# A change to a kernel

A Trainium2 kernel in raw Bass. Each change is traced through the code before it is run; then its result is given, and at the end why.

## The inputs

From the reference program:

~~~python
D_MODEL = 1024
BATCH = 1
SEQ = 256
DEPTH = 1
CHUNK = 64
Q_BLOCK = 128
TOKEN_BLOCK = 128
EPS = 1e-6
SB_HEADS = 8
SB_HEAD_DIM = 64
SB_WIDTH = SB_HEADS * SB_HEAD_DIM
MLA_HEADS = 8
MLA_NOPE_DIM = 64
MLA_ROPE_DIM = 32
MLA_QK_DIM = MLA_NOPE_DIM + MLA_ROPE_DIM
MLA_V_DIM = 64
MLA_Q_RANK = 384
MLA_KV_RANK = 256
MLA_WIDTH = MLA_HEADS * MLA_V_DIM
ROPE_THETA = 10000.0
MIX_WIDTH = SB_WIDTH + MLA_WIDTH
IN_SPLITS = (SB_WIDTH, 2 * SB_WIDTH, 3 * SB_WIDTH,
             3 * SB_WIDTH + MLA_Q_RANK,
             3 * SB_WIDTH + MLA_Q_RANK + MLA_KV_RANK)
IN_PROJ_WIDTH = 3 * SB_WIDTH + MLA_Q_RANK + MLA_KV_RANK + MLA_ROPE_DIM
PEER_HEADS = 8
PEER_N_KEYS = 128
PEER_N_EXPERTS = PEER_N_KEYS * PEER_N_KEYS
PEER_KEY_DIM = 256
PEER_HALF_DIM = PEER_KEY_DIM // 2
PEER_TOPK = 16
DEPTH_2 = 2
GRID_W = 64
CTX_LEN = 256
FOURIER_WIDTH = D_MODEL // 4
FOURIER_GROUPS = 4
FOURIER_GROUP_DIM = FOURIER_WIDTH // FOURIER_GROUPS
DIFF_WIDTH = D_MODEL - FOURIER_WIDTH
def setup_inputs(seed=0):
    out = dict(first_inputs(seed))
    for name, value in second_inputs(seed + 1).items():
        if name != "x":
            out[name + "_2"] = value
    return out
def setup_inputs(seed=0):
    import zlib
    import numpy as np
    out = dict(_drawn_inputs(seed))
    spreads = {}
    factors = {'cq_norm': 5.559,
     'ckv_norm': 3.715,
     'q_norm': 4.879,
     'k_norm': 4.94,
     'sb_out_norm': 4.996,
     'mla_out_norm': 5.003,
     'ffn_norm': 8.0,
     'peer_w_q': 4.932,
     'peer_sub_keys': 4.917,
     'peer_u': 5.431,
     'peer_v': 4.919,
     'mix_norm_g_2': 2.792,
     'ev_lambda_q2_2': 8.0,
     'ev_lambda_k2_2': 8.0,
     'ev_subln_g_2': 25.98,
     'od_pw1_b_2': 43.292,
     'od_dw_b_2': 34.499,
     'od_ln_g_2': 91.336,
     'od_ln_b_2': 200.0,
     'od_pw2_b_2': 156.907,
     'ada_b_2': 3.474,
     'ffn_norm_g_2': 8.0,
     'ev_lambda_q1_2': 6.025,
     'ev_lambda_k1_2': 3.77}
    for name, (base, spread) in spreads.items():
        noise = np.random.default_rng([zlib.crc32(name.encode()), seed]).standard_normal(out[name].shape)
        drawn = base * np.exp(spread * noise) if base else spread * noise
        out[name] = __import__('jax').numpy.asarray(drawn.astype(out[name].dtype))
    for name, factor in factors.items():
        out[name] = (out[name] * factor).astype(out[name].dtype)
    return out
~~~

## The kernel

This version passes the check below. Parts that the changes do not touch are left out, as marked.

~~~python
from contextlib import ExitStack
import numpy as np
import concourse.bass as bass
from concourse import mybir
ALU = mybir.AluOpType
ACT = mybir.ActivationFunctionType
F32 = mybir.dt.float32
F32R = mybir.dt.float32r
I32 = mybir.dt.int32
U32 = mybir.dt.uint32
AX = mybir.AxisListType
P = 128
T = 256
# ... lines 14 to 21 left out
NKEY, TOPK, PH = 128, 16, 8
J = 128
UT = J // 2
# ... lines 25 to 28 left out
CONV = 31
PADL = CONV // 2
PE_CONV = (3, 4, 5, 6, 7)
TAPG = -(-CONV // 4)
# ... lines 33 to 37 left out
NB = 4
LAMBDA_INIT = 0.2
FF_PEEL, FF_UNROLL, FF_LOOPS = 3, 4, 4
GB = 4
ROUND = 12582912.0
ADA_U = 32
IN_ORDER = (6, 7, 8, 0, 1, 2, 3, 4, 5)
def plan_tiles():
# ... lines 46 to 48 left out
    t += [("u", c) for c in range(J)]
    t += [("v", c) for c in range(J)]
# ... lines 51 to 53 left out
    for layer in range(2):
# ... lines 55 to 83 left out
def plan_groups():
# ... lines 85 to 105 left out
    g += [("uw", c) for c in range(UT, J)]
    g += [("g", c) for c in range(T // GB)]
# ... lines 108 to 124 left out
TILES = plan_tiles()
GROUPS = plan_groups()
TILE_NO = {name: n for n, name in enumerate(TILES)}
GROUP_NO = {name: n for n, name in enumerate(GROUPS)}
assert len(TILE_NO) == len(TILES) and len(GROUP_NO) == len(GROUPS)
IN_BANK = (5, 6, 9)
BY_LOGS = 6
NORM_CHUNKS = (8, 3, 2, 4, 4, 8, 8, 8, 8, 8, 8, 8, 8)
def squares_before(k):
    return sum((n + 1) // 2 for n in NORM_CHUNKS[:k])
BY_POOL = ("in", "pq", "u", "ek", "ev", "eq", "ef", "pw1", "a", "b")
# ... lines 136 to 143 stand in the diff
    return sum(by_pool(t) for t in TILES[:n])
def dve_no(n):
    return split_no(n) - pool_no(n)
def at(it, per, value, n):
    v = value(n)
    return v if it is None else it * (value(n + per) - v) + v
LAST_TILE = {("u", c): TILE_NO["u", 2 * c + 1] for c in range(UT // 2)}
LAST_TILE |= {("uw", c): TILE_NO["u", c] for c in range(UT, J)}
LAST_TILE |= {(k, c): TILE_NO[k, 2 * c + 1] for k, n in (("in", 9), ("pq", 8), ("pw1", 8)) for c in range(n)}
# ... lines 153 to 156 left out
LAST_TILE |= {("vs", q): TILE_NO["v", J - 1] for q in range(4)}
# ... lines 158 to 165 left out
PARAMS = [("attn_norm", 8), ("cq_norm", 3), ("ckv_norm", 2), ("sb_out_norm", 4), ("mla_out_norm", 4),
          ("ffn_norm", 8), ("ada_b", 96), ("mix_norm_g", 16), ("ffn_norm_g", 16), ("subln", 1),
          ("pw1_b", 16), ("dw_w", PE_CONV[0] * CONV), ("dw_p", len(PE_CONV) * TAPG * 4), ("dw_b", 8), ("ln_g", 8), ("ln_b", 8), ("pw2_b", 8),
          ("final_g", 8), ("cc", 16), ("lambdas", 4), ("q_norm", 96), ("k_norm", 96), ("fw", 128)]
CONSTS = [("ident", 128), ("iota", 128), ("ntri", 128), ("nones", 128),
          ("mask", ATT), ("invf", 16), ("eye32", 32)]
CONSTS2 = [("cos", T), ("sin", T), ("dc", 128), ("ds", 128), ("ct", 2 * T), ("nst", 2 * T)]
# ... lines 173 to 178 left out
def build(nc, d):
    with ExitStack() as ctx:
# ... lines 181 to 186 left out
        arena = sb("arena", [P, J * T])
# ... lines 188 to 195 left out
        fgh, fgl = (nc.alloc_sbuf_tensor_at(name, [P, 2, T], F32R, offset=arena_at + 4 * (J * T - n * 2 * T))
# ... lines 197 to 207 left out
        rT = sb("rT", [P, 4, T])
# ... lines 209 to 215 left out
        acc_all = ctx.enter_context(nc.psum_tensor("acc_all", [P, 2048], F32))
        acc = [acc_all[:, 512 * i:512 * (i + 1)] for i in range(4)]
# ... lines 218 to 222 left out
        ident, iota = con("ident"), con("iota")
        ntri, nones, mask = con("ntri"), con("nones"), con("mask")
        def cut(spec, base=0):
# ... lines 226 to 229 left out
            assert at <= J * T, at
# ... lines 231 to 256 left out
        a2 = cut([("qT", 4096), ("sc", 4096), ("cand", 2048), ("oh", 2048)], base=J * T // 2)
# ... lines 258 to 261 left out
        a2r = cut([("s", 256), ("iu", 256), ("i", 256), ("b", 128), ("bu", 128), ("ab", 256), ("au", 256),
                   ("out", TB * 384)], base=J * T // 2 + 12288)
# ... lines 264 to 269 left out
        oneA = sq[:, 0:2 * GB * P].rearrange("p (b g n) -> p b g n", b=2, g=GB)
        oneB = sq[:, 1024:1024 + 2 * GB * P].rearrange("p (b g n) -> p b g n", b=2, g=GB)
# ... lines 272 to 357 left out
        rows_by_dve, rows_by_act, rows_by_pool = sem("rows_by_dve"), sem("rows_by_act"), sem("rows_by_pool")
        distances = sem("distances")
        ada_used = sem("ada_used")
# ... lines 361 to 386 left out
        def used(eng, n, it=None, per=0):
            eng.wait_ge(tile_used, at(it, per, split_no, n + 1))
        def split_high(n, it=None, per=0):
# ... lines 390 to 395 left out
        def split_low(eng, n, it=None, per=0):
            q = split_no(n)
            eng.wait_ge(high_ready, at(it, per, split_no, n) + 1)
            if q >= 2:
                eng.wait_ge(tile_used, at(it, per, split_no, n) - 1)
            mine = low_by_pool if by_pool(TILES[n]) else low_by_dve
            eng.tensor_tensor(wl[:, q % 2, :], ring[:, n % NS, :], wh[:, q % 2, :], ALU.subtract)\
                .then_inc(mine, 1)
        def low_ready(eng, n, it=None, per=0):
            if by_pool(TILES[n]):
# ... lines 406 to 408 left out
        def is_split(n):
            return n < len(TILES) and TILES[n][0] in BY_POOL + BY_DVE
# ... lines 411 to 425 left out
        def up_no(layer, f, it=None):
# ... lines 427 to 433 left out
            def do(self, ins):
                ins.then_inc(self.s, 1)
                self.n += 1
                self.eng.wait_ge(self.s, self.n)
        def over_ff(eng, step):
            for f in range(FF_PEEL):
                step(f)
            with eng.Fori(0, FF_LOOPS) as it:
                for i in range(FF_UNROLL):
                    step(FF_PEEL + i, it)
            for f in range(FF_PEEL + FF_UNROLL * FF_LOOPS, NF):
# ... lines 445 to 448 left out
        def _(sp):
# ... lines 450 to 453 left out
            def released(n, it=None, per=0):
                kind, c = TILES[n][0:2]
                if is_split(n):
                    low_ready(sp, n, it, per)
                elif kind == "sk":
                    full(sp, ("ss", 1, 2 * c + 1))
                elif kind == "wo" and c < 4:
                    sp.wait_ge(wo_first, c + 1)
                elif kind == "wo":
                    full(sp, ("wo", c - 4))
                else:
                    full(sp, (kind, c // 2))
            def load(n, it=None, per=0):
                name = TILES[n]
# ... lines 468 to 486 left out
            def load_ada(m, it=None):
                if m >= 2:
                    sp.wait_ge(ada_used, m - 1 if it is None else it * 2 + (m - 1))
# ... lines 490 to 497 left out
            while n < len(TILES):
                kind = TILES[n][0]
# ... lines 500 to 504 left out
                if kind == "u" and TILES[n][1] == NS:
# ... lines 506 to 510 left out
                elif kind == "u" and TILES[n][1] == UT:
                    load_both(n, 0)
                    with sp.Fori(0, UT // NS - 1) as it:
                        load_both(n + NS, 2, it)
                    n += UT
                elif kind == "v" and TILES[n][1] == NS:
                    full(sp, ("g", T // GB - 1))
                    load_ada(ADA_U)
                    load_ada(ADA_U + 1)
                    count = J // NS - 1
                    with sp.Fori(0, count) as it:
                        load_both(n, ADA_U + 2, it)
                    n += NS * count
                elif kind == "a" and TILES[n][2] == FF_PEEL:
                    with sp.Fori(0, FF_LOOPS) as it:
                        for i in range(3 * FF_UNROLL):
                            load(n + i, it, 3 * FF_UNROLL)
                    n += 3 * FF_UNROLL * FF_LOOPS
                else:
                    load(n)
                    n += 1
            for q in range(4):
                sp.wait_ge(final, q + 1)
                sp.dma_start(d["out"][:, 2 * q:2 * q + 2, :], h[:, 2 * q:2 * q + 2, :]).then_inc(out_stored, 16)
            sp.wait_ge(out_stored, 64)
        @block.tensor
        def _(pe):
# ... lines 538 to 585 left out
            def features(ps, kind, c, src, chunks=(0, 1), ready=None):
                for m in chunks:
                    w = w8(tile(kind, 2 * c + m))
# ... lines 589 to 619 left out
            def split_features(kind, c, groups, turn=None, chunks=(0, 1)):
                banks = [(bank(name), parts) for name, parts in groups]
                for m in chunks:
                    split_product(TILE_NO[kind, 2 * c + m],
# ... lines 624 to 626 left out
            def split_tokens(tiles, width, blocks):
                at_k, starts = 0, range(0)
                for n in tiles:
                    per = SLOT // width
                    if n == tiles[0]:
                        first = {}
                        for q, (out, bank_no, parts, tb) in enumerate(blocks):
                            first.setdefault(bank_no, q * per)
                        starts = first.values()
# ... lines 636 to 653 left out
            def spread(bank_no, last=None):
                for k in range(4):
                    last = mm(acc[bank_no][:, k * P:(k + 1) * P],
                              csil[:, 4 * (bank_no % 2) + k, bank_no // 2:bank_no // 2 + 1].broadcast_to([P, P]), ident,
                              start=True, stop=True)
                return last
            def keep_busy(n):
                for _ in range(n):
                    mm(acc[3][:, 0:P], ones, ones, start=True, stop=True)
# ... lines 663 to 721 left out
            for i, new, one, two_, three, four in attention_rounds():
# ... lines 723 to 747 left out
                if three is not None:
# ... lines 749 to 754 left out
                    outputs(acc[1], lambda tb: sbv[:, tb, 64 * three:64 * three + 64], two["pa"][:, three % 2, :], three)\
                        .then_inc(o_done, 1)
                if four is not None:
# ... lines 758 to 760 left out
                    outputs(acc[3], lambda tb: vt[:, tb, four, :], two["PT"][:, four % 2, :], four).then_inc(mo_done, 1)
            norm(3, 4)
            norm(4, 4)
            def output_half(ps, n, k0):
                w = tile("wo", n).rearrange("p (k n) -> p k n", k=4)
                for m in range(2):
                    for k in range(4):
                        last = mm(ps[:, m * T:(m + 1) * T], w[:, k, m * P:(m + 1) * P], mixed[:, k0 + k, :],
                                  start=(k0 + m + k == 0), stop=(k0 + k == 7), skip_group_check=True)
# ... lines 770 to 830 left out
            for c in range(T // GB):
                ps = bank(("g", c))
                pe.wait_ge(rows_by_dve, c + 1)
                pe.wait_ge(rows_by_act, c + 1)
                pe.wait_ge(rows_by_pool, c + 1)
                for g in range(GB):
                    last = mm(ps[:, g * P:(g + 1) * P], oneA[:, c % 2, g, :], oneB[:, c % 2, g, :], start=True, stop=True)
# ... lines 838 to 840 left out
            def expert_out(it=None, first=False):
                for j in range(KC):
# ... lines 843 to 853 left out
                    products(hh, wh, start=first and j == 0)
# ... lines 855 to 857 left out
            expert_out(first=True)
            with pe.Fori(1, J // KC) as it:
# ... lines 860 to 870 left out
            for m in range(4):
                raw_product(TILE_NO["eq", m], acc[m], T + 2, sums=6 if m == 0 else None, turn=1)
# ... lines 873 to 878 left out
            k0 = bank(("k", 0))
            keys_of(k0, 0, h_parts, False)
            pe.wait_ge(late_loaded, 32)
            drained(pe, ("f", 0))
            for tb in range(TB):
                ps = bank(("fy", tb))
                for n, m in enumerate(("dc", "ds")):
# ... lines 886 to 889 left out
            fills(keys_of(k0, 1, h_parts, False), ("k", 0))
# ... lines 891 to 916 left out
            split_tokens([TILE_NO["ev", 2 + m] for m in range(4)], 512,
                         [(acc[2 * s + tb][:, :], (s, tb), parts, tb) for s, parts in enumerate((hc_parts, h_parts))
                          for tb in range(TB)])
            pe.wait_ge(rotated, 2)
            for what, i in diff_order():
# ... lines 922 to 927 left out
                elif what == "aT":
# ... lines 929 to 933 left out
                    for s in range(4):
                        last = nc.tensor.transpose(acc[i % 2][:, s * P:(s + 1) * P], E01[0][i % 3][:, s * P:(s + 1) * P], ident)
                    last.then_inc(aT_made, 1)
                elif what == "o2":
# ... lines 938 to 940 left out
                    for s in range(4):
                        last = mm(acc[2][:, 0:T], vall[:, s, i * VD:(i + 1) * VD], aT[i % 2][:, s, :],
                                  start=(s == 0), stop=(s == 3), skip_group_check=True)
                    last.then_inc(o2_made, 1)
                else:
                    pe.wait_ge(o2_moved, i + 1)
                    for tb in range(TB):
                        n = 2 * (2 * i + tb)
                        last = mm(acc[3][:, n:n + 2], osq[:, i, tb * P:(tb + 1) * P], ones[:, 0:2], start=True, stop=True,
# ... lines 950 to 961 left out
            def ffn(layer):
# ... lines 963 to 971 left out
                def down(f, it):
                    q = NF * layer + f
                    pe.wait_ge(fg_low, q + 1 if it is None else it * FF_UNROLL + (q + 1))
                    split_product(TILE_NO["d", layer, f],
                                  [(acc[c // 2][:, (c % 2) * T:(c % 2 + 1) * T], chunk(c), fgh[:, f % 2, :], fgl[:, f % 2, :])
                                   for c in range(KC)], range(0, KC, 2) if f == 0 else (), it=it, per=per)
                def last_down():
# ... lines 979 to 983 left out
                    for c in range(KC):
                        out = acc[c // 2][:, (c % 2) * T:(c % 2 + 1) * T]
# ... lines 986 to 1000 left out
            def replicas(c):
# ... lines 1002 to 1005 left out
                for b in range(4):
                    if n:
                        pe.wait_ge(rep_moved, 4 * (n - 1) + b + 1)
                    for r in range(4):
                        last = mm(acc[b][32 * r:32 * r + 32, 0:REPW], ident[:, 32 * b:32 * b + 32],
# ... lines 1011 to 1028 left out
            for what, c in conv_order():
                if what == "pw1" and c < 2:
                    for m in range(2):
                        raw_product(TILE_NO["pw1", 2 * c + m], acc[2 * c + m], T + 2, sums=9 if c == m == 0 else None, turn=3)
                elif what == "pw1":
                    split_features("pw1", c, [(("pw1", c), h_parts)], turn=4 if c == 2 else None)
                elif what == "rep":
                    replicas(c)
                elif what == "mean":
# ... lines 1038 to 1053 left out
        def _(act):
            st = Steps(act, act_step)
            A = nc.scalar.activation
            def norm(k, src, n, waits, prev=None, piece_ready=None, gain=None, shift=None, first=None, first_at=0, second_at=2):
# ... lines 1058 to 1062 left out
                if shift is not None:
                    A(raw_h[:, :, T:T + 1], shift.unsqueeze(2), ACT.Copy).then_inc(shift_high, 1)
                if prev is not None:
                    full(act, prev)
                for q in range((n + 1) // 2):
                    if first is not None and q == first_at:
                        split_high(first)
                    if first is not None and q == second_at:
                        split_high(first + 1)
# ... lines 1072 to 1155 left out
            for c in IN_ORDER:
# ... lines 1157 to 1164 left out
                elif c < 4:
                    ins = A(sbk[:, 2 * c - 4:2 * c - 2, :], ps[:, :], ACT.Copy)
                elif c < 6:
                    ins = A(sbv[:, c - 4, :], ps[:, :], ACT.Copy)
                elif c == 6:
                    ins = A(cq[:, 0:2, :], ps[:, :], ACT.Copy)
                elif c == 7:
# ... lines 1172 to 1185 left out
                elif c == 8:
# ... lines 1187 to 1190 left out
                elif c == 0:
                    rootof(2)
                    latent_ready("uq")
                elif c == 1:
                    latent_ready("ukv")
            nc.scalar.preload_act_table_set("natural_log_exp_and_others")
            for i, new, one, two_, three, four in attention_rounds():
# ... lines 1198 to 1229 left out
                if three is not None and three % 2:
                    act.wait_ge(o_done, three + 1)
                    A(sbT[:, three // 2, :], acc[1][:, 0:T], ACT.Copy).then_inc(o_moved, 1)
# ... lines 1233 to 1235 left out
                if four is not None and four % 2:
                    act.wait_ge(mo_done, four + 1)
                    A(mlaT[:, four // 2, :], acc[3][:, 0:T], ACT.Copy).then_inc(mo_moved, 1)
# ... lines 1239 to 1242 left out
            norm(5, x[:, :, :], KC, [], prev=("norm", 4), piece_ready=lambda q: drained(act, ("wo", q)),
                 gain=par("ffn_norm"), first=TILE_NO["pq", 0], first_at=3, second_at=3)
# ... lines 1245 to 1264 left out
            def activate(it):
                for i in range(NB):
                    n = t0 + 2 * i
                    b = (g0 + i) % NB
                    for m in (n + 2, n + 3):
                        split_high(m, it, 2 * NB)
                    used(act, n + 1, it, 2 * NB)
                    A(arena[:, bass.ds(it * (NB * 512) + i * 512, 512)], psr[b][:, :], ACT.Gelu).then_inc(bank_drained[b], 1)
            def gelu_pair(c, it=None):
                for n in (c, c + 1):
                    b, ub = use(GROUP_NO["uw", n], NB)
# ... lines 1276 to 1282 stand in the diff
                    if it is not None or is_split(n + 2):
                        split_high(n + 2, it, NB)
                    used(act, n, it, NB)
# ... lines 1286 to 1291 stand in the diff
                    activate(it)
                act.wait_ge(router_max, tb + 1)
                A(r_b[:, :, :], r_b[:, :, :], ACT.Exp).then_inc(router_exp, 1)
            for n in range(2):
                ps = full(act, ("rt", n))
                A(rT[:, 3, n * P:(n + 1) * P], ps[:, 2 * P:3 * P], ACT.Copy, scale=-1.0)
                drains(A(rT[:, 0:3, n * P:(n + 1) * P], ps[:, 0:3 * P].rearrange("p (q t) -> p q t", q=3), ACT.Copy),
                       ("rt", n))
            nc.scalar.preload_act_table_set("gelu_and_others")
# ... lines 1301 to 1308 stand in the diff
                    full(act, ("g", g_no - 2))
                mine = (0, GB - 1) if g_no % 2 else (GB - 1,)
                for g in mine:
                    ins = A(oneA[:, g_no % 2, g, :], iota, ACT.Abs, scale=-1.0, bias=rT[:, 0, t + g:t + g + 1])
                ins.then_inc(distances, 1)
                act.wait_ge(distances, g_no + 1)
                for g in mine:
                    row = oneA[:, g_no % 2, g, :]
                    ins = A(row, row, ACT.Relu, scale=rT[:, 3, t + g:t + g + 1], bias=rT[:, 2, t + g:t + g + 1])
                ins.then_inc(rows_by_act, 1)
# ... lines 1319 to 1325 stand in the diff
                a = j * T if it is None else it * (KC * T) + j * T
                part = arena[:, a:a + T] if it is None else arena[:, bass.ds(a, T)]
                A(hh[:, j % KC, :], part, ACT.Copy).then_inc(c_high, 1)
            for i in range(NB):
                drained(act, ("g", T // GB - 1 - i))
            c_highs(0)
            c_highs(1)
            def step(j, it=None):
                used(act, t0 + j, it, KC)
                c_highs(j + 2, it)
                split_high(t0 + j + 2, it, KC)
            with act.Fori(0, J // KC - 1) as it:
                for j in range(KC):
                    step(j, it)
            for j in range(J - KC, J - 2):
                step(j)
            used(act, TILE_NO["v", J - 1])
# ... lines 1343 to 1346 left out
            norm(6, x[:, :, :], KC, [], prev=None, piece_ready=lambda q: drained(act, ("vt", q)),
                 gain=gsc[:, 1, :], shift=mod(0, 0), first=TILE_NO["eq", 0])
# ... lines 1349 to 1393 left out
            for s in range(4):
                A(vall[:, s, 0:512], acc[s][:, :], ACT.Copy).then_inc(values_in, 1)
            for what, i in diff_order():
# ... lines 1397 to 1406 left out
                elif what == "aT":
# ... lines 1408 to 1410 left out
                    A(aT[i // 2 % 2][:, :, (i % 2) * P:(i % 2 + 1) * P],
                      acc[i % 2][:, :].rearrange("p (s t) -> p s t", s=4), ACT.Copy).then_inc(aT_moved, 1)
                elif what == "o2":
                    act.wait_ge(o2_made, i + 1)
                    A(osq[:, i, :], acc[2][:, 0:T], ACT.Square)
                    A(oT[:, i, :], acc[2][:, 0:T], ACT.Copy).then_inc(o2_moved, 1)
            act.wait_ge(o_summed, H2)
            inverse_root(small[:, 20:32], small[:, 8:20], acc[3][:, 0:4 * H2:2], VD).then_inc(o_root, 1)
# ... lines 1419 to 1464 left out
            norm(8, x[:, :, :], KC, [(("rt2", 2), None)], prev=("norm", 7), piece_ready=lambda q: drained(act, ("eo", q)),
                 gain=gsc[:, 2, :], shift=mod(0, 3), first=TILE_NO["a", 0, 0], first_at=3, second_at=3)
# ... lines 1467 to 1469 left out
            norm(9, x[:, :, :], KC, [], prev=("norm", 8), piece_ready=added(0, 2),
                 gain=gsc[:, 3, :], shift=mod(1, 0), first=TILE_NO["pw1", 0])
# ... lines 1472 to 1494 left out
            def replicas(c):
# ... lines 1496 to 1498 left out
                for b in range(4):
                    act.wait_ge(rep_made, 4 * n + b + 1)
                    A(rep[:, n % 2, b, :], acc[b][:, 0:REPW], ACT.Copy).then_inc(rep_moved, 1)
            for what, c in conv_order():
                if what == "pw1":
                    gate_of(c)
                elif what == "rep":
                    replicas(c)
                elif what == "conv":
# ... lines 1508 to 1516 left out
            norm(11, x[:, :, :], KC, [], prev=("norm", 10), piece_ready=added(X_ADDS["ffn0"]),
                 gain=gsc[:, 4, :], shift=mod(1, 3), first=TILE_NO["a", 1, 0], first_at=3, second_at=3)
# ... lines 1519 to 1524 left out
        def _(dve):
            V = nc.vector
            st = Steps(dve, dve_step)
            TT, TS, STT = V.tensor_tensor, V.tensor_scalar, V.scalar_tensor_tensor
            def norm(k, n=D, out=None):
# ... lines 1530 to 1533 left out
                if k in IN_BANK:
                    TS(ms[:, :], ps[:, 0:T], 1.0 / n, EPS, ALU.mult, ALU.add).then_inc(mean_made, 1)
                    dve.wait_ge(root, k + 1)
                    V.reciprocal(rinv[:, :], rms[:, :]).then_inc(inverted, 1)
                    dve.wait_ge(inverted, IN_BANK.index(k) + 1)
                    return
                drains(TS(ms[:, :], ps[:, 0:T], 1.0 / n, EPS, ALU.mult, ALU.add), ("norm", k))
                dve.wait_ge(root, k + 1)
                st.do(V.reciprocal(rinv[:, :] if out is None else out, rms[:, :]))
# ... lines 1543 to 1589 left out
            def raw_low_parts(n):
                split_low(nc.vector, n)
# ... lines 1592 to 1597 left out
            def shift_low(turn, shift):
                dve.wait_ge(shift_high, turn)
                TT(raw_h[:, :, T + 1:T + 2], shift.unsqueeze(2), raw_h[:, :, T:T + 1], ALU.subtract)
            def raw_shift(dst, ps, bias=None):
                st.do(V.tensor_reduce(dst, ps[:, T:T + 2], AX.X, ALU.add))
                if bias is not None:
                    st.do(TT(dst, dst, bias, ALU.add))
            def modulate(src, dst, gain, shift, signal):
                n0 = st.n
                for c in range(0, KC, 2):
                    TT(dst[:, c:c + 2, :], src[:, c:c + 2, :], rinv[:, :].unsqueeze(1).broadcast_to([P, 2, T]), ALU.mult)\
                        .then_inc(dve_step, 1)
                    st.n += 1
                for c in range(KC):
                    dve.wait_ge(dve_step, n0 + c // 2 + 1)
                    ins = TS(dst[:, c, :], dst[:, c, :], gain[:, c:c + 1], shift[:, c:c + 1], ALU.mult, ALU.add)
# ... lines 1614 to 1617 left out
            V.memset(eps, EPS).then_inc(ones_made, 1)
            V.memset(ones, 1.0).then_inc(ones_made, 1)
            norm(0, out=acc[1][:, 0:T])
# ... lines 1621 to 1623 left out
            normalise(0, par("attn_norm"), inverse=acc[1][:, 0:T])
# ... lines 1625 to 1629 left out
            st.do(TS(small[:, 5:6], small[:, 4:5], LAMBDA_INIT, None, ALU.add))
            lam_s = small[:, 5:6]
            st.do(TS(small[:, 6:7], par("subln"), 1.0 - LAMBDA_INIT, None, ALU.mult))
            subln = small[:, 6:7]
            pos, ang, turns, args = small[:, 56:58], rope_t[:, 0, 0:32], rope_t[:, 1, 0:32], rope_t[:, 3, 0:32]
            st.do(V.tensor_copy(pos, pos_i[:, :]))
            st.do(TT(ang.rearrange("p (b n) -> p b n", b=TB), con("invf").unsqueeze(1).broadcast_to([P, TB, 16]),
                     pos.unsqueeze(2).broadcast_to([P, TB, 16]), ALU.mult))
            st.do(TS(turns, ang, 1.0 / (2 * np.pi), ROUND, ALU.mult, ALU.add))
            st.do(TS(turns, turns, ROUND, None, ALU.subtract))
# ... lines 1640 to 1644 left out
            st.do(TS(args, ang, 3.1415925, -3.1415925, ALU.min, ALU.max))
            st.do(TS(rope_t[:, 3, 32:64], args, -1.0, None, ALU.mult))
            st.do(TT(rope_t[:, 3, 32:64], rope_t[:, 3, 32:64], args, ALU.max))
            TS(rope_t[:, 3, 32:64], rope_t[:, 3, 32:64], -1.0, float(np.pi / 2), ALU.mult, ALU.add)\
# ... lines 1649 to 1656 left out
            for n, (src, gname) in enumerate(((qt, "q_norm"), (kt, "k_norm"))):
# ... lines 1658 to 1661 left out
                if n:
                    for tb in range(TB):
                        st.do(V.tensor_copy(kt[:, tb, :, NOPE:QKD],
                                            kpe[:, tb, :].unsqueeze(1).broadcast_to([P, H1, ROPE])))
# ... lines 1666 to 1668 left out
                st.do(V.tensor_reduce(hm, tsq[:, :, :], AX.X, ALU.add))
                TS(hm, hm, 1.0 / QKD, EPS, ALU.mult, ALU.add).then_inc(head_ms, 1)
                dve.wait_ge(head_root, n + 1)
                st.do(V.reciprocal(hr, hr))
                st.do(TT(flat, flat, hr.unsqueeze(2).broadcast_to([P, 16, QKD]), ALU.mult))
                st.do(TT(flat, flat, par(gname).unsqueeze(1).broadcast_to([P, 16, QKD]), ALU.mult))
                x1, x2 = src[:, :, :, NOPE:NOPE + 16], src[:, :, :, NOPE + 16:QKD]
                sn, cs = (sc_[:, q, :, :].unsqueeze(2).broadcast_to([P, TB, H1, 16]) for q in range(2))
# ... lines 1677 to 1682 left out
            for i, new, one, two_, three, four in attention_rounds():
                if two_ is not None:
# ... lines 1685 to 1690 left out
                    st.do(V.reciprocal(stat[:, b, 6:8], stat[:, b, 4:6]))
                    e = two["E"][:, b, :]
                    TS(e[:, 0:P], e[:, 0:P], sm(b, 6), None, ALU.mult)
                    TS(e[:, P:ATT], e[:, P:ATT], sm(b, 7), None, ALU.mult).then_inc(probs, 1)
# ... lines 1695 to 1707 left out
                if one is not None:
                    b = one % 2
                    ps = full(dve, ("s", one))
                    st.do(V.memset(ps[0:64, 0:ATT].rearrange("p (a c) -> p a c", a=6)[:, 1:6:4, :], -1e30))
                    V.reduce_max(sm(b, 0), ps[:, 0:P], AX.X)
                    st.do(V.reduce_max(sm(b, 1), ps[:, P:ATT], AX.X))
                    TS(stat[:, b, 2:4], stat[:, b, 0:2], -QKD ** -0.5, None, ALU.mult).then_inc(neg_max, 1)
# ... lines 1715 to 1731 left out
            for c in range(2):
                ps = full(dve, ("pq", c))
                drains(TT(qT[:, 2 * c:2 * c + 2, :], ps[:, :].rearrange("p (c t) -> p c t", c=2),
                          rinv[:, :].unsqueeze(1).broadcast_to([P, 2, T]), ALU.mult), ("pq", c))
            def top16(vals, idx, rows):
                for m, r in enumerate(rows):
                    ins = V.max(vals[:, m, 0:8], r)
                st.do(ins)
                for m, r in enumerate(rows):
                    V.max_index(idx[:, m, 0:8], vals[:, m, 0:8], r)
                for m, r in enumerate(rows):
                    ins = V.match_replace(out=r, in_to_replace=vals[:, m, 0:8], in_values=r, imm_value=-3.0e38)
                st.do(ins)
                for m, r in enumerate(rows):
                    ins = V.max(vals[:, m, 8:16], r)
                st.do(ins)
                for m, r in enumerate(rows):
                    ins = V.max_index(idx[:, m, 8:16], vals[:, m, 8:16], r)
                st.do(ins)
            s_h = r_s[:, :, :].rearrange("p (h c) k -> p h c k", c=2)
            i_at = acc[1][:, 256:512]
            i_h = i_at.rearrange("p (h c k) -> p h c k", h=PH, c=2)
            steps = acc[1][:, 0:TOPK]
            st.do(V.tensor_copy(steps, iota[:, 0:TOPK]))
            for tb in range(TB):
# ... lines 1757 to 1759 left out
                st.do(V.tensor_copy(i_at, a2r["iu"].bitcast(U32)))
                first = acc[1][:, 128:256].rearrange("p (h k) -> p h k", h=PH)
                st.do(V.tensor_copy(first, s_h[:, :, 0, :]))
                st.do(TT(cand.rearrange("p h (a b) -> p h a b", a=TOPK),
                         first.unsqueeze(3).broadcast_to([P, PH, TOPK, TOPK]),
                         s_h[:, :, 1, :].unsqueeze(2).broadcast_to([P, PH, TOPK, TOPK]), ALU.add))
                top16(r_b, r_bu, [cand[:, m, :] for m in range(PH)])
                st.do(V.tensor_copy(small[:, 40:48], r_b[:, :, 0]))
                TT(r_b[:, :, :], r_b[:, :, :], small[:, 40:48].unsqueeze(2).broadcast_to([P, PH, TOPK]),
                   ALU.subtract).then_inc(router_max, 1)
                flat = a2r["bu"].bitcast(U32)
                TS(r_au[:, 0, :], flat, 4, None, ALU.logical_shift_right)
                st.do(TS(r_au[:, 1, :], flat, 15, None, ALU.bitwise_and))
                st.do(V.tensor_copy(r_ab[:, :, :], r_au[:, :, :]))
                for c in range(2):
                    st.do(TT(oh, steps.unsqueeze(1).broadcast_to([P, PH * TOPK, TOPK]),
                             r_ab[:, c, :].unsqueeze(2).broadcast_to([P, PH * TOPK, TOPK]), ALU.is_equal))
                    o4 = a2["oh"].rearrange("p (h k a) -> p h k a", h=PH, k=TOPK)
                    st.do(TT(o4, o4, i_h[:, :, c, :].unsqueeze(2).broadcast_to([P, PH, TOPK, TOPK]), ALU.mult))
                    st.do(V.tensor_reduce(r_out[:, tb, c, :], oh, AX.X, ALU.add))
                dve.wait_ge(router_exp, tb + 1)
                st.do(V.tensor_reduce(small[:, 48:56], r_b[:, :, :], AX.X, ALU.add))
                st.do(V.reciprocal(small[:, 48:56], small[:, 48:56]))
                TT(r_out[:, tb, 2, :].rearrange("p (h k) -> p h k", h=PH), r_b[:, :, :],
                   small[:, 48:56].unsqueeze(2).broadcast_to([P, PH, TOPK]), ALU.mult).then_inc(routed, 1)
            def modulation(m):
# ... lines 1786 to 1790 left out
                STT(out=w, in0=w, scalar=1.0, in1=c_rows[0], op0=ALU.mult, op1=ALU.mult,
                    accum_out=ada[:, m, 0:1]).then_inc(ada_used, 1)
            def biases():
                dve.wait_ge(ada_used, NADA)
                ada_b = par("ada_b")
                st.do(TT(ada[:, 0:2 * KC, 1], ada[:, 0:2 * KC, 1], ada_b[:, 0:2 * KC], ALU.add))
                TT(ada[:, :, 0], ada[:, :, 0], ada_b, ALU.add).then_inc(ada_ready, 1)
            def gains():
                dve.wait_ge(ada_ready, 1)
                mg, fgn = par("mix_norm_g"), par("ffn_norm_g")
                for n, (layer, part, col, g) in enumerate(((0, 1, 1, mg), (0, 1, 0, mg), (0, 4, 0, fgn),
                                                           (1, 1, 0, mg), (1, 4, 0, fgn))):
                    st.do(STT(out=gsc[:, n, :], in0=mod(layer, part, col), scalar=1.0,
                              in1=g[:, 8 * layer:8 * layer + 8], op0=ALU.add, op1=ALU.mult))
            other = arena[:, J * T - D:J * T]
# ... lines 1806 to 1834 stand in the diff
                for i in range(NB):
                    onto(it, i)
                    rows_of(it * (NB * GB) + (i + 2) * GB, i % 2)
            for i in range(NB):
                onto(n_it - 1, i)
                if i < 2:
                    rows_of(T - 2 * GB + i * GB, i)
            t0 = TILE_NO["v", 0]
            def c_lows(j, it=None):
                a = j * T if it is None else it * (KC * T) + j * T
                part = arena[:, a:a + T] if it is None else arena[:, bass.ds(a, T)]
                dve.wait_ge(c_high, j + 1 if it is None else it * KC + (j + 1))
                TT(hl[:, j % KC, :], part, hh[:, j % KC, :], ALU.subtract).then_inc(c_low, 1)
            def step(j, it=None):
                used(dve, t0 + j, it, KC)
                c_lows(j + 2, it)
                split_low(nc.vector, t0 + j + 2, it, KC)
            for j in range(2):
                c_lows(j)
                split_low(nc.vector, t0 + j)
            for j in range(J - 2):
                step(j)
                if j % 2 == 0:
                    modulation(ADA_U + j // 2)
# ... lines 1859 to 1861 left out
            used(dve, TILE_NO["v", J - 1])
            for half in range(2):
                drains(V.tensor_copy(vtok[:, 2 + half, :], full(dve, ("vs", 2 + half))[:, :]), ("vs", 2 + half))
# ... lines 1865 to 1878 left out
            for m in range(4):
                used(dve, TILE_NO["eq", m])
                raw_shift(small[:, 8 + m:9 + m], acc[m])
                st.do(TT(qf[:, m, :], acc[m][:, 0:T], rinv[:, :], ALU.mult))
                st.do(TS(qf[:, m, :], qf[:, m, :], small[:, 8 + m:9 + m], None, ALU.add))
# ... lines 1884 to 1887 left out
            for n in range(2):
# ... lines 1889 to 1892 left out
                for r in range(0, P, 64):
                    V.tensor_copy(rot[r:r + 32, :, :], src[r + 32:r + 64, :, :])
                    ins = V.tensor_copy(rot[r + 32:r + 64, :, :], src[r:r + 32, :, :])
# ... lines 1896 to 1899 left out
                TT(rot[:, :, :], rot[:, :, :], c2["sin"].unsqueeze(1).broadcast_to([P, H2, T]), ALU.mult)
                st.do(TT(src, src, c2["cos"].unsqueeze(1).broadcast_to([P, H2, T]), ALU.mult))
# ... lines 1902 to 1904 left out
            for i in range(2 * H2 + 1):
                if i < 2 * H2:
                    b = i % 2
                    for c in range(2):
                        ps = full(dve, ("s2", i, c))
                        ins = V.reduce_max(sm(b, c), ps[:, :], AX.X)
                    st.do(ins)
                    TS(stat[:, b, 2:4], stat[:, b, 0:2], -SBD ** -0.5, None, ALU.mult).then_inc(neg_max2, 1)
                if i >= 1:
# ... lines 1914 to 1917 left out
                    st.do(V.reciprocal(stat[:, b, 6:8], stat[:, b, 4:6]))
                    st.do(TT(sm(b, 7), sm(b, 7), lam_s, ALU.mult))
                    e0, e1 = E01[0][n % 3], E01[1][n % 3]
                    st.do(TS(e1, e1, sm(b, 7), None, ALU.mult))
# ... lines 1922 to 1924 left out
            for p_ in range(3):
                part = slice(4 * p_, 4 * p_ + 4)
                TT(roots[:, part, :], ident.unsqueeze(1).broadcast_to([P, 4, P]),
                   small[:, 20 + 4 * p_:24 + 4 * p_].unsqueeze(2).broadcast_to([P, 4, P]), ALU.mult).then_inc(o_spread, 1)
# ... lines 1929 to 1947 left out
            def ffn(layer):
# ... lines 1949 to 1954 left out
                def step(f, it=None):
                    ga, gb = GROUP_NO["fa", layer, f], GROUP_NO["fb", layer, f]
                    ba, bb = ga % NB, gb % NB
                    if f > 1:
                        dve.wait_ge(a_right, up_no(layer, f, it))
                        TT(fs[:, f % 2, :], psr[ba][:, 0:T], rights[0], ALU.add).then_inc(bank_drained[ba], 1)
                        split_low(nc.vector, TILE_NO["d", layer, f - 1], it, per)
                    q = NF * layer + f + 1
                    if f < 2 and it is None:
# ... lines 1964 to 1967 left out
                        def gate():
# ... lines 1969 to 1971 left out
                                op0=ALU.add, op1=ALU.mult).then_inc(gated, 1)
                        def gated_low():
                            dve.wait_ge(fg_high, q)
                            TT(fgl[:, f, :], fg[:, f, :], fgh[:, f, :], ALU.subtract).then_inc(fg_low, 1)
                        rescale_a(f)
                        if f == 0:
                            raw_low_parts(TILE_NO["a", layer, 1])
                            rescale_b()
                            def second():
# ... lines 1981 to 1987 stand in the diff
                            gated_low()
                        return
                    dve.wait_ge(b_right, up_no(layer, f, it))
                    TT(psr[bb][:, T:2 * T], psr[bb][:, 0:T], rights[1], ALU.add).then_inc(b_summed, 1)
                    dve.wait_ge(b_summed, up_no(layer, f, it))
                    dve.wait_ge(silu_made, up_no(layer, f, it))
                    TT(fg[:, f % 2, :], psr[bb][:, T:2 * T], fs[:, f % 2, :], ALU.mult).then_inc(bank_drained[bb], 1)
                    dve.wait_ge(bank_drained[bb], at(it, 2 * FF_UNROLL, lambda g: g // NB + 1, gb))
                    nc.vector.nop().then_inc(gated, 1)
                    if it is None and f == NF - 1:
                        split_low(nc.vector, TILE_NO["d", layer, NF - 1])
# ... lines 1999 to 2003 left out
                for f in range(KC):
# ... lines 2005 to 2008 left out
                    STT(out=x[:, f, :], in0=acc[f // 2][:, (f % 2) * T:(f % 2 + 1) * T],
# ... lines 2010 to 2025 left out
            def gate(c):
                if c < 2:
                    used(dve, TILE_NO["pw1", 2 * c + 1])
                    for m in range(2):
                        n = 2 * m + c
                        raw_shift(small[:, 8 + n:9 + n], acc[2 * c + m], pb[:, 2 * c + m:2 * c + m + 1])
                    TT(csig[:, c, :], acc[2 * c + 1][:, 0:T], rinv[:, :], ALU.mult).then_inc(rescaled, 1)
                    up = upad[:, c, PADL:PADL + T]
                    st.do(TT(up, acc[2 * c][:, 0:T], rinv[:, :], ALU.mult))
# ... lines 2035 to 2043 left out
            def convolve(k0, k1):
                n = len(chunks)
                with dve.Fori(k0, k1) as k:
                    for i, c in enumerate(chunks):
                        dve.wait_ge(dve_step, k * n + (st.n + i - k0 * n - n + 1))
                        STT(out=cv[:, c, :], in0=upad[:, c, bass.ds(k, T)], scalar=dw[:, bass.ds(k + c * CONV, 1)],
                            in1=cv[:, c, :], op0=ALU.mult, op1=ALU.add).then_inc(dve_step, 1)
                st.n += (k1 - k0) * n
            for c in chunks:
                gate(c)
            for c in chunks:
                if c < 2:
                    dve.wait_ge(gated_raw, c + 1)
                else:
                    drained(dve, ("pw1", c))
# ... lines 2059 to 2067 stand in the diff
            nc.vector.nop().then_inc(conv_sum, 1)
            ps = full(dve, ("mean", 0))
            for c in range(0, KC, 2):
                STT(out=xc[:, c:c + 2, :], in0=ps[:, 0:T].unsqueeze(1).broadcast_to([P, 2, T]), scalar=-1.0 / D,
                    in1=cv[:, c:c + 2, :], op0=ALU.mult, op1=ALU.add).then_inc(centred, 1)
            dve.wait_ge(centred, 4)
            drains(nc.vector.nop(), ("mean", 0))
            norm(10)
            for c in range(KC):
# ... lines 2077 to 2079 left out
            for c in range(4):
                ps = full(dve, ("pw2", c))
                for m in range(2):
                    f = 2 * c + m
                    ins = TS(cv2[:, f, :], ps[:, m * T:(m + 1) * T], par("pw2_b")[:, f:f + 1],
# ... lines 2085 to 2102 left out
        def _(pool):
            def lows(n, count):
                with pool.Fori(0, count // 4) as it:
                    for i in range(4):
                        split_low(nc.gpsimd, n + i, it, 4)
                for i in range(count - count % 4, count):
                    split_low(nc.gpsimd, n + i)
            split_low(nc.gpsimd, 0)
            pool.wait_ge(h_low, 4)
            split_low(nc.gpsimd, 1)
            lows(2, 16)
            lows(TILE_NO["pq", 4], 12)
            lows(TILE_NO["u", 0], J)
            drained(pool, ("rt", 0))
            drained(pool, ("rt", 1))
            pool.wait_ge(ada_used, ADA_U)
            for c in range(T // GB):
                if c >= 2:
                    full(pool, ("g", c - 2))
                for g in (1, 2):
                    t = c * GB + g
                    ins = nc.gpsimd.tensor_scalar(oneA[:, c % 2, g, :], iota, rT[:, 0, t:t + 1], rT[:, 2, t:t + 1],
                                                  ALU.is_equal, ALU.mult)
# ... lines 2126 to 2134 left out
            half = TAPG * 4 // 2
            def diagonal(n):
                for _ in range(min(n, len(pieces))):
                    i, k = pieces.pop(0)
                    nc.gpsimd.tensor_tensor(
                        diag[:, i, k * TAPG // 2:(k + 1) * TAPG // 2, :].rearrange("p k (b n) -> p (k b) n", n=32),
                        con("eye32").unsqueeze(1).broadcast_to([P, half, 32]),
                        dw[:, i, k * half:(k + 1) * half].unsqueeze(2).broadcast_to([P, half, 32]),
                        ALU.mult).then_inc(diagonals, 1)
# ... lines 2144 to 2149 stand in the diff
                    if layer == 0 and it is None:
                        if f == 2:
                            nc.gpsimd.memset(a4["up"], 0.0).then_inc(padded, 1)
                        diagonal(1 if f == 2 else 3)
                over_ff(pool, step)
            ffn(0)
            assert not pieces
            lows(TILE_NO["pw1", 4], 12)
            ffn(1)
def constants():
# ... lines 2160 to 2162 left out
    c = {"ident": np.eye(P), "iota": np.broadcast_to(p, (P, P)),
# ... lines 2164 to 2167 left out
    c["invf"] = np.broadcast_to(inv.astype(f), (P, 16))
# ... lines 2169 to 2175 left out
    c["ds"] = np.kron(np.eye(2), np.sin(a) / 8)
# ... lines 2177 to 2192 left out
def kernel(**inputs):
# ... lines 2194 to 2205 left out
    for n, k in enumerate(("q1", "k1", "q2", "k2")):
# ... lines 2207 to 2209 left out
    dw[:CONV] = a["od_dw_w_2"][0].reshape(CONV, KC, P)
    params = {
# ... lines 2212 to 2217 left out
        "dw_w": dw[:CONV, 0:PE_CONV[0]].transpose(2, 1, 0).reshape(P, -1),
# ... lines 2219 to 2222 left out
        "lambdas": lam, "q_norm": np.broadcast_to(a["q_norm"], (P, QKD)),
        "k_norm": np.broadcast_to(a["k_norm"], (P, QKD)), "fw": fw,
    }
    c1, c2 = constants()
    arrays = {
# ... lines 2228 to 2237 left out
        "peer_u": np.ascontiguousarray(
            a["peer_u"][0].reshape(P, J, KC, P).transpose(1, 3, 2, 0)).reshape(J, P, -1),
        "peer_v": np.ascontiguousarray(a["peer_v"][0].reshape(P, J, D).transpose(1, 0, 2)),
# ... lines 2241 to 2249 left out
    d = {n: nc.dram_tensor(f"in_{n}", v.shape, mybir.dt.from_np(v.dtype), kind="ExternalInput").ap()
         for n, v in arrays.items()}
    d["out"] = nc.dram_tensor("out_0", (P, KC, T), F32, kind="ExternalOutput").ap()
# ... lines 2253 to 2255 left out
~~~

## The check

Each version is built for the chip and then run in the instruction-level simulator with its race detector on. The run must end, and the outputs must be finite and agree with the reference within bounds. A version can fail by a data race, a semaphore race, a deadlock, NaN or inf, wrong values, a read of memory that it has not written, or a refusal by the build. The simulator fills memory that was never written with NaN and refuses most reads of bytes that still belong to an earlier tile.

## Change 1, to the kernel above

~~~diff
--- before.py
+++ after.py
@@ -136,8 +136,9 @@
 BY_DVE = ("v", "d")
 RAW_TILES = [(kind, c) for kind in ("pq", "eq", "pw1") for c in range(4)]
 RAW_TILES += [(kind, layer, f) for layer in range(2) for f in range(2) for kind in ("a", "b")]
+FIRST_DOWN = [("d", layer, 0) for layer in range(2)]
 def by_pool(t):
-    return t[0] in BY_POOL and t not in RAW_TILES
+    return t[0] in BY_POOL and t not in RAW_TILES or t in FIRST_DOWN
 def split_no(n):
     return sum(t[0] in BY_POOL + BY_DVE for t in TILES[:n])
 def pool_no(n):
@@ -1276,7 +1277,7 @@
                     act.wait_ge(bank_drained[b], ub + 1 if it is None else it + (ub + 1))
                 part = arena[:, c * T:(c + 2) * T] if it is None else arena[:, bass.ds(it * (NB * T) + c * T, 2 * T)]
                 A(part, part, ACT.Gelu).then_inc(activated, 1)
-            def activate_wide(first, it=None):
+            def activate_wide(first, it=None, rows=None):
                 for i in range(NB):
                     c = first + i
                     n = TILE_NO["u", c]
@@ -1286,6 +1287,8 @@
                     A(rights[i], psr[GROUP_NO["uw", c] % NB][:, T:2 * T], ACT.Copy).then_inc(right_moved, 1)
                     if i % 2 == 0 and c > UT:
                         gelu_pair(c - 2, it)
+                    if rows is not None and i == 2:
+                        rows()
             turns = UT // NB
             for tb, (lo, hi) in enumerate(((0, 3), (3, turns // 2))):
                 with act.Fori(lo, hi) as it:
@@ -1301,8 +1304,6 @@
             activate_wide(UT)
             with act.Fori(0, UT // NB - 2) as it:
                 activate_wide(UT + NB, it)
-            activate_wide(J - NB)
-            gelu_pair(J - 2)
             def weigh(g_no):
                 t = g_no * GB
                 if g_no >= 2:
@@ -1319,7 +1320,9 @@
             drained(act, ("rt", 0))
             drained(act, ("rt", 1))
             act.wait_ge(ada_used, ADA_U)
-            for c in range(T // GB):
+            activate_wide(J - NB, rows=lambda: weigh(0))
+            gelu_pair(J - 2)
+            for c in range(1, T // GB):
                 weigh(c)
             t0 = TILE_NO["v", 0]
             def c_highs(j, it=None):
@@ -1806,29 +1809,30 @@
             dve.wait_ge(c_spread, 1)
             drained(dve, ("rt", 0))
             drained(dve, ("rt", 1))
+            keys = acc[2][:, 0:P]
+            def rows_of(t, b):
+                if b == 0:
+                    TS(oneA[:, b, 0, :], keys, rT[:, 0, bass.ds(t, 1)], rT[:, 2, bass.ds(t, 1)], ALU.is_equal, ALU.mult)
+                TT(oneB[:, b, :, :], keys.unsqueeze(1).broadcast_to([P, GB, P]),
+                   rT[:, 1, bass.ds(t, GB)].unsqueeze(2).broadcast_to([P, GB, P]), ALU.is_equal).then_inc(rows_by_dve, 1)
             modulation(0)
             for c in range(UT, J):
+                if c == J - 1:
+                    st.do(V.tensor_copy(keys, iota))
+                    rows_of(0, 0)
+                    rows_of(GB, 1)
                 dve.wait_ge(right_moved, c - UT + 1)
                 drains(TT(arena[:, c * T:(c + 1) * T], psr[GROUP_NO["uw", c] % NB][:, 0:T], rights[c % NB], ALU.add),
                        ("uw", c))
                 if c % 2 == 0 and c < J - 2:
                     modulation((c - UT) // 2 + 1)
             act_out = arena[:, :].rearrange("p (j t) -> p j t", t=T)
-            keys = acc[2][:, 0:P]
-            st.do(V.tensor_copy(keys, iota))
-            def rows_of(t, b):
-                if b == 0:
-                    TS(oneA[:, b, 0, :], keys, rT[:, 0, bass.ds(t, 1)], rT[:, 2, bass.ds(t, 1)], ALU.is_equal, ALU.mult)
-                TT(oneB[:, b, :, :], keys.unsqueeze(1).broadcast_to([P, GB, P]),
-                   rT[:, 1, bass.ds(t, GB)].unsqueeze(2).broadcast_to([P, GB, P]), ALU.is_equal).then_inc(rows_by_dve, 1)
             def onto(it, i):
                 b = (GROUP_NO["g", 0] + i) % NB
                 dve.wait_ge(bank_full[b], it + bank_fills(("g", i)))
                 part = act_out[:, :, bass.ds(it * (NB * GB) + i * GB, GB)]
                 TT(part, psr[b][:, :].rearrange("p (g n) -> p n g", g=GB), part, ALU.mult)\
                     .then_inc(bank_drained[b], 1)
-            rows_of(0, 0)
-            rows_of(GB, 1)
             n_it = T // GB // NB
             dve.wait_ge(activated, UT // 2)
             with dve.Fori(0, n_it - 1) as it:
@@ -1981,7 +1985,7 @@
                                 gated_low()
                                 raw_low_parts(TILE_NO["b", layer, 1])
                             normalise((3, 5)[layer], gsc[:, (2, 4)[layer], :], mod(layer, 3),
-                                      {0: gate, 1: second, 2: lambda: split_low(nc.vector, TILE_NO["d", layer, 0])})
+                                      {0: gate, 1: second})
                         else:
                             rescale_b()
                             gate()
@@ -2059,9 +2063,10 @@
                 TS(cv[:, c, :], upad[:, c, 0:T], dw[:, c * CONV:c * CONV + 1], par("dw_b")[:, c:c + 1],
                    ALU.mult, ALU.add).then_inc(dve_step, 1)
             st.n += len(chunks)
-            taps = (1, 4, 5, 8, 12, 16, CONV)
+            taps = (1, 1, 3, 5, 8, 12, CONV)
             for i, (k0, k1) in enumerate(zip(taps, taps[1:])):
-                convolve(k0, k1)
+                if k1 > k0:
+                    convolve(k0, k1)
                 if i < len(PE_CONV):
                     gate(PE_CONV[i])
             dve.wait_ge(dve_step, st.n)
@@ -2144,6 +2149,8 @@
             def ffn(layer):
                 def step(f, it=None):
                     if f < 2 and it is None:
+                        if f:
+                            split_low(nc.gpsimd, TILE_NO["d", layer, 0])
                         return
                     for what in ("a", "b"):
                         split_low(nc.gpsimd, TILE_NO[what, layer, f], it, 3 * FF_UNROLL)
~~~

### Trace

**Step 1: the hunks in order.**
1. `FIRST_DOWN` and `by_pool`: the tiles `("d", 0, 0)` and `("d", 1, 0)` move to the Pool side. This touches `low_by_pool`, `low_by_dve`, `pool_no`, `dve_no`.
2. `activate_wide` gains `rows`, which is called after i == 2.
3. ACT: `activate_wide(J - NB)` and `gelu_pair(J - 2)` leave their place before `weigh`.
4. ACT: they reappear after `drained(act, ("rt", ...))` and `act.wait_ge(ada_used, ADA_U)`. `weigh(0)` runs inside, and the loop starts at 1.
5. DVE: `keys` in `acc[2]`, `rows_of(0, 0)` and `rows_of(GB, 1)` move into the loop over c, at c == J - 1. They write `oneA`, `oneB` and increment `rows_by_dve`.
6. DVE: callback 2 of `normalise`, the low part of `("d", layer, 0)`, is dropped.
7. DVE: `taps` becomes `(1, 1, 3, 5, 8, 12, CONV)`, and an empty interval skips `convolve`.
8. Pool: `split_low` of `("d", layer, 0)` at f == 1.

**Step 2: hunks 1, 6 and 8, the low parts.** The expression parses as `(in BY_POOL and not RAW) or in FIRST_DOWN`. `split_low` picks `low_by_pool` through `by_pool(TILES[n])`, and the SP's `released` goes through `low_ready`, which branches on the same function, so the producer and that consumer switch together.

Does Pool meet its tiles in tile order? The loader's loop starts at `("a", layer, 3)` with 12 tiles for four steps, and DVE handles `("d", layer, f - 1)` in step f. That fits an order a1, b1, d0, a2, b2, d1, although the plan itself is left out. Pool does d0 at f = 1, then a2 and b2 at f = 2: the same order.

The removed DVE instruction took its own count with it, because `dve_no = split_no - pool_no`. In the loop, `at(...)` uses differences between n and n + 12, a range that contains no f = 0 tile. The new call waits on `high_ready` for q + 1 and on `tile_used` for q - 1 by itself, and its operands `ring`, `wh` and `wl` are fed to the same `split_low(nc.gpsimd, ...)` elsewhere, in SBUF. `tensor_tensor` on GpSimd is legal there. Nothing found here.

**Step 3: hunk 7, the taps.** The pairs are (1,1), (1,3), (3,5), (5,8), (8,12), (12,31). The union is still 1 to 30. The six iterations give `gate(PE_CONV[i])` for i = 0 to 4 as before. A skipped trip adds nothing to `st.n`. For (1,3), the wait at k = 1, i = 0 evaluates to n + `st.n` - n - n + 1 = `st.n` - n + 1, the same form as before. It closes.

**Step 4: hunk 5, the rows on DVE.** At c = 127 DVE first does `tensor_copy(keys, iota)` through `st.do`, which waits for the result, then the two `rows_of`. `rT` is ready, since `drained(dve, ("rt", 1))` stands above the loop. Could a modulation still be using `sq`, which `oneA` overlays? Modulations run when c is even and c < 126, so the last is at c = 124, before the `tensor_copy` at c = 127 whose completion `st.do` waits for. Who else reads `acc[2]` at that time cannot be fully seen, since lines that set `c_rows` are left out. No fault is shown.

**Step 5: hunks 2 to 4, the order on ACT.** Before the change ACT ran all of `activate_wide` and only then met `act.wait_ge(ada_used, ADA_U)`. Now it runs:
- `activate_wide(UT)`: c = 64 to 67;
- the Fori of UT // NB - 2 = 14 trips from `UT + NB`: c = 68 to 71 on the first, 96 to 99 at `it` = 7, 120 to 123 on the last;
- `drained` of the two `rt` groups;
- `act.wait_ge(ada_used, 32)`;
- `activate_wide(124)`: c = 124 to 127.

Each c gives one `.then_inc(right_moved, 1)`. When ACT reaches the wait, `right_moved` stands at 15 × 4 = 60 at most.

The question is whether `ada_used` can reach 32 by then. Its printed increment is the one in `modulation`, `accum_out=ada[:, m, 0:1]).then_inc(ada_used, 1)`, one per call. The count per call agrees with `load_ada`, which waits for m - 1 before loading m, and with `biases`, which waits for `NADA`. DVE's calls are:
- `modulation(0)` before the loop: 1;
- c = 64: `modulation(1)`: 2;
- c = 94: `modulation(16)`: 17;
- c = 122: (122 - 64) // 2 + 1 = 30, `modulation(30)`: 31;
- c = 124: `modulation(31)`: 32.

The call at c = 124 follows, in the same trip, `dve.wait_ge(right_moved, c - UT + 1)`, which is `wait_ge(right_moved, 61)`. The increment from 60 to 61 is the `A(rights[0], ...)` of `activate_wide(124)` at i = 0, which now stands behind ACT's wait for 32.

**Step 6: can anything break the cycle?** DVE's queue holds the wait for 61 ahead of `modulation(31)`. The Trainium skill's PSUM page gives VectorE and ScalarE queues as strict FIFO, so neither engine passes its blocked instruction. The remaining modulations, from `modulation(ADA_U + j // 2)` on, come far later on DVE. Pool also waits with `pool.wait_ge(ada_used, ADA_U)` and increments nothing printed on `ada_used`. The SP only waits on it. So `ada_used` rests at 31 and `right_moved` at 60, on every schedule.

Does a different value of a constant change the arithmetic? `J = 128`, `UT = J // 2 = 64`, `NB = 4` and `ADA_U = 32` are printed. In the old order ACT reached 64 on `right_moved` before asking for 32, so the same counts were satisfiable.

**Step 7: the rest of the ACT change.** `weigh(0)` after i == 2 needs no group g, since g_no < 2 skips `full`. `gelu_pair(J - 4)` comes at i = 0 and i = 2 inside as before. The distances count is 1 for g_no 0, then rises in order. None of this is reached.

**Step 8: weighing.** The low-part move, the taps and the DVE rows show no fault. The cycle between ACT (`ada_used` ≥ 32, standing at 31) and DVE (`right_moved` ≥ 61, standing at 60) involves printed waits alone and is met on every schedule, before any row of the gate matrix is used and before the FFN and the convolution. The forecast is that the run stops in a deadlock in the wide half of the expert activation.

Verdict before the run: it deadlocks (chance of passing: 3 in 100).

### Result

The version deadlocked.

~~~text
DeadlockException: Deadlock detected!
simulate(): machine quiescent with 30 timeline(s) still parked — deadlock:
  core 0 I-12377: parked on SemWait { wait: SyncWait { sync_type: semaphore, id: 104, ant_name: Some("high_ready"), wait_mode: sem_ge_reg, wait_value: None, wait_reg: Some("Pool_tmp_12374") }, receive_overhead_ns: 8 }
  core 0 I-2431: parked on SemWait { wait: SyncWait { sync_type: semaphore, id: 104, ant_name: Some("high_ready"), wait_mode: sem_ge_reg, wait_value: None, wait_reg: Some("PE_tmp_2428") }, receive_overhead_ns: 29 }
  core 0 I-296: parked on SemWait { wait: SyncWait { sync_type: semaphore, id: 105, ant_name: Some("low_by_pool"), wait_mode: sem_ge_imm, wait_value: Some(157), wait_reg: None }, receive_overhead_ns: 0 }
  core 0 I-7478: parked on SemWait { wait: SyncWait { sync_type: semaphore, id: 178, ant_name: Some("ada_used"), wait_mode: sem_ge_imm, wait_value: Some(32), wait_reg: None }, receive_overhead_ns: 4 }
[cut]
~~~

## Trying a fix

Step 5 found it. I-7478, parked on `ada_used` for 32, is ACT's `act.wait_ge(ada_used, ADA_U)`; the cut message omits DVE's wait for `right_moved` 61. The wait must follow the increment to 61 yet precede `weigh(0)`'s writes, so it belongs inside `rows`.

~~~diff
--- before.py
+++ after.py
@@ -1320,6 +1320,8 @@
             drained(act, ("rt", 0))
             drained(act, ("rt", 1))
-            act.wait_ge(ada_used, ADA_U)
-            activate_wide(J - NB, rows=lambda: weigh(0))
+            def first_rows():
+                act.wait_ge(ada_used, ADA_U)
+                weigh(0)
+            activate_wide(J - NB, rows=first_rows)
             gelu_pair(J - 2)
             for c in range(1, T // GB):
~~~

At i == 2 ACT has raised `right_moved` to 63, so DVE passes its wait for 61 and issues `modulation(31)`, which brings `ada_used` to 32. DVE asks for 64 only at c = 127, after that. The weights for `modulation(31)` are likely loaded already, since the SP loads them before the v tiles. The remaining risk is a hidden overlap of `keys` or the early rows with left-out buffers, or the order of the moved low parts. Chance of passing: 82 in 100.

The patched version failed with a data race.

~~~text
RaceCondition: Single-core race (core 0)
WRITE(ring) without proper synchronization with prior op READ(ring) which is DVE instruction #1311, but this WRITE is only synchronized with DVE instructions through #1310. The current op is SDMA packets on HWDGE queue of SP (qSPDynamicHW) engines 0,1,2,3,4,5,6,7,8,9,10,11,12,13,14,15 (#457 on engine 0).
Prior Instruction I-11485 : DVE TensorTensor wait:S[tile_used]>=R[DVE_tmp_11482] out=[dt.float32r@wl_set:[[2048, 128], [1, 1024]]] in=[dt.float32@ring_set:[[4096, 128], [1, 1024]], dt.float32r@wh_set:[[2048, 128], [1, 1024]]] op=AluOpType.subtract  update:S[low_by_dve]++1
[cut]
~~~

### A second try, on top of the first

The run shows the first fault gone; another one that it hid now shows. The cut message has SDMA packets of SP's queue overwriting `ring` without proper synchronization with the prior read of it by DVE's register-waited `TensorTensor`, which counts on `low_by_dve`. The ring row is 4096 and a slot 1024, so NS is 4. Likely, the tiles run a2, b2, d1, a3, and SP's loop load at i = 0 releases n - 4, which is d0. `low_ready` chooses the semaphore once, from that base tile: hunk 1 makes it `low_by_pool`. On later trips the same wait stands for d4, d8 and d12, whose low parts DVE makes. Its stride is 9 Pool tiles instead of 8 too, so it can even ask too much. A repair must keep d0 out of the loop's bases. Loading one trip ahead of SP's loop does so in both layers, and leaves d0 with Pool.

~~~diff
--- before.py
+++ after.py
@@ -524,7 +524,10 @@
                     n += NS * count
                 elif kind == "a" and TILES[n][2] == FF_PEEL:
-                    with sp.Fori(0, FF_LOOPS) as it:
-                        for i in range(3 * FF_UNROLL):
-                            load(n + i, it, 3 * FF_UNROLL)
+                    trip = 3 * FF_UNROLL
+                    for i in range(trip):
+                        load(n + i)
+                    with sp.Fori(0, FF_LOOPS - 1) as it:
+                        for i in range(trip):
+                            load(n + trip + i, it, trip)
                     n += 3 * FF_UNROLL * FF_LOOPS
                 else:
~~~

The first trip releases d0 on `low_by_pool` with a plain count. The loop's bases then start at d4, on `low_by_dve`, and a trip adds 8 Pool and 4 DVE tiles for every base. The tiles loaded stay 12 + 3 × 12 = 48, and a trip is a multiple of the four slots. The risks are the left-out body of `load`, if it is tied to the loop's first tile, and another left-out wait whose loop base is d0. Chance of passing: 82 in 100.

The patched version passed the check.

The passing run confirms that both faults are gone; it was not run on a chip. The patch cures the race: SP's loads still release slots inside a loop, d0 stays with Pool, and nothing is given up except one looped trip, now written out. The tile order and the body of `load` were guessed. So was the stride of 9: it holds if the left-out count in `low_ready` is taken over the tiles before the released one. If it is taken up to and including that tile, a trip from d0 adds 8, and the wait is still on the wrong semaphore. "must keep d0 out of the loop's bases" is too strong: choosing the semaphore for d4, d8 and d12 separately would also do. No run tested the taps alone.

## Why change 1 failed

Two engines that each hold a wait in front of the increment the other needs never proceed. This comes from the code and from the strict FIFO queues of ScalarE and VectorE. Before the change, ACT finished the whole wide half before it asked. A chip has the same waits and queues, so it would hang too (not run).

The second fault has its own rule: a wait in a loop keeps the semaphore of its base tile, so a tile and its successors a trip apart must share that semaphore, unless something else orders the access after the other producer's work. Before hunk 1 they did share one.

The trace in hindsight. Step 5 decided the first fault, and its 60, 61 and 31 recount correctly; step 6 closed the cycle.

Step 7 is false at "`gelu_pair(J - 4)` comes at i = 0 and i = 2": the call is `gelu_pair(c - 2, it)`, so 122 at i = 0 and 124 at i = 2.

Step 2's "a range that contains no f = 0 tile" looked at the tiles loaded, not at those released. The race in the second run, and its absence from the patched version, bear out that the loop also reached back to the f = 0 down tile, though the tile plan and the body of `load` are left out. "Nothing found here" missed this, and so did step 8 where it says that the low-part move shows no fault. Step 2's "the producer and that consumer switch together" holds for d0 alone: in SP's loop the wait took the branch of d0 also for down tiles that DVE still makes. The passing run met no fault in what steps 3 and 4 cleared.

To carry over. When a wait is moved ahead of a block on one engine's queue, count the increments that block makes and check whether the engine being waited for needs any of them first. When a tile changes its producing engine, check also loops whose waits reach back to that tile.
